# A change to a kernel

A Trainium2 kernel in raw Bass. Each change is traced through the code before it is run; then its result is given, and at the end why.

## The inputs

From the reference program:

~~~python
D_MODEL = 1024
BATCH = 1
SEQ = 512
DEPTH = 1
N_GROUPS = 4
GROUP_WIDTH = D_MODEL // N_GROUPS
HEAD_DIM = 64
GROUP_HEADS = GROUP_WIDTH // HEAD_DIM
CONV_CH = GROUP_WIDTH
CONV_WIDTH = 3
NSA_HEADS = GROUP_HEADS
CMP_LEN = 32
CMP_STRIDE = 16
SLC_LEN = 64
N_SLC = 16
WINDOW = 512
CMP_HIDDEN = GROUP_WIDTH
MLA_HEADS = GROUP_HEADS
Q_LORA = 3 * GROUP_WIDTH // 4
KV_LORA = GROUP_WIDTH // 2
NOPE_DIM = HEAD_DIM
ROPE_DIM = HEAD_DIM // 2
V_DIM = HEAD_DIM
ROPE_THETA = 10000.0
SB_HEADS = GROUP_HEADS
N_BUCKETS = 32
MAX_DISTANCE = 128
D_FF = 4 * D_MODEL
Q_BLOCK = 128
EPS = 1e-6
A_SIZES = [CONV_CH] * 3
NSA_SIZES = [NSA_HEADS * HEAD_DIM] + [HEAD_DIM] * 6 + [3 * NSA_HEADS]
MLA_SIZES = [Q_LORA, KV_LORA, ROPE_DIM]
SB_SIZES = [SB_HEADS * HEAD_DIM] * 3
IN_SIZES = A_SIZES + NSA_SIZES + MLA_SIZES + SB_SIZES
IN_COLS = sum(IN_SIZES)
f32 = jnp.float32
RET_HEADS = 4
RET_DK = 128
RET_DV = 256
RET_CHUNK = 128
GLA_HEADS = 4
GLA_DK = 128
GLA_DV = 256
GLA_RANK = 16
def setup_inputs(seed=0):
    out = dict(first_inputs(seed))
    for name, value in second_inputs(seed + 1).items():
        if name != "x":
            out[name + "_2"] = value
    return out
def setup_inputs(seed=0):
    import zlib
    import numpy as np
    out = dict(_drawn_inputs(seed))
    spreads = {}
    factors = {'conv_b': 3.803,
     'nsa_q_norm': 7.627,
     'nsa_k_norm': 7.966,
     'mla_q_a_norm': 5.567,
     'mla_kv_norm': 3.912,
     'mla_q_norm': 6.123,
     'mla_k_norm': 5.59,
     'norm2_w': 2.71,
     'ret_norm_w_2': 28.0,
     'ret_norm_b_2': 64.0,
     'gla_b_alpha_2': 13.322,
     'gla_norm_w_2': 27.656,
     'attn_sinks_2': 45.512,
     'rel_bias': 3.444,
     'out_norm_w': 3.502,
     'norm_mix_pre_2': 4.314,
     'norm_mix_post_2': 8.0,
     'norm_ffn_pre_2': 7.184,
     'norm_ffn_post_2': 8.0}
    for name, (base, spread) in spreads.items():
        noise = np.random.default_rng([zlib.crc32(name.encode()), seed]).standard_normal(out[name].shape)
        drawn = base * np.exp(spread * noise) if base else spread * noise
        out[name] = __import__('jax').numpy.asarray(drawn.astype(out[name].dtype))
    for name, factor in factors.items():
        out[name] = (out[name] * factor).astype(out[name].dtype)
    return out
~~~

## The kernel

This version passes the check below. Parts that the changes do not touch are left out, as marked.

~~~python
from contextlib import ExitStack
import numpy as np
import concourse.bass as bass
from concourse import mybir
ALU = mybir.AluOpType
ACT = mybir.ActivationFunctionType
F32 = mybir.dt.float32
F32R = mybir.dt.float32r
AX = mybir.AxisListType.X
P = 128
T = 512
NT = T // P
D = 1024
KD = D // P
# ... lines 15 to 18 left out
N_CMP = (T - CMP_LEN) // CMP_STRIDE + 1
NH = 4
HD = 64
# ... lines 22 to 25 left out
F2 = 2816 // P
HALF2 = F2 // 2
GC = 64
# ... lines 29 to 36 stand in the diff
    for name, n in (("norm1", 8), ("conv_w", 6), ("conv_b", 2), ("nsa_q", 1), ("nsa_k", 2), ("mla_qa", 2),
                    ("mla_kv", 1), ("mla_q", 1), ("mla_k", 1), ("out_norm", 8), ("norm2", 8), ("pos", 32),
                    ("pre", 8), ("post", 8), ("ret_w", 8), ("ret_b", 8), ("b_alpha", 4), ("gla_w", 8),
                    ("fpre", 8), ("fpost", 8), ("sinks", 16), ("head_of", 4)):
# ... lines 41 to 45 left out
def plan():
    order, slots = [], {}
# ... lines 48 to 50 left out
    def fm(name, src="h"):
        lin(name, "fm", 1, src)
    def together(names, src="h"):
        first = len(order)
        for name in names:
            fm(name, src)
        ends = order[first:]
        del order[first:]
        return (lambda k0, k1: ("fmk", tuple(names), src, k0, k1)), ends
    def quarters(name, src="h"):
# ... lines 61 to 68 left out
    def tm(name, ns, cols):
        return [lambda s=s: lin((name, "s", s), "tm", 1, name, cols, s, ns) for s in range(ns)]
    def sqs(key, n):
        return [("sq", key, c) for c in range(n)]
# ... lines 73 to 81 left out
        for i, step in enumerate(main):
# ... lines 83 to 86 left out
        for step in filler[n:]:
# ... lines 88 to 93 left out
    def F(name, src="h"):
        return lambda: fm(name, src)
    def run(steps):
        for step in steps:
            put(step)
# ... lines 99 to 106 left out
    part, ends = together(("kvc", "ksw"))
# ... lines 108 to 138 left out
    cut = len(sbs) - 7
# ... lines 140 to 148 left out
    part, ends = together([("wout", c) for c in range(3)])
# ... lines 150 to 156 left out
    part, ends = together([("up1", 0, c) for c in range(3)])
    run([part(0, KD)] + ends)
    for half in range(2):
# ... lines 160 to 171 left out
    part, ends = together([("rq", 0), ("rk", 0), ("rq", 1)])
# ... lines 173 to 197 left out
    run([F(("wk", c)) for c in range(2)] + tm("wv", 2, 256))
# ... lines 199 to 201 left out
    weave(attention([tuple(("swa", c, hf, qt) for hf in range(2)) for c in range(8) for qt in range(NT)]), filler)
    run(branch(2, [("swa_split", 0)]))
# ... lines 204 to 222 stand in the diff
N_SLOTS = sum(n for _, n in SLOTS.values())
WHOLE = [SLOTS[s[1]][0] for s in ORDER if s[0] == "cmp_up"]
# ... lines 225 to 235 stand in the diff
lora mla_k mla_q mla_rot sb_sp sb_exp sb_a sb_pe conv_y y_ready p_conv hid_s hid x_ready ret_s ret_a ret_d ret_done sil
o_ready m_ready gla_v gla_s gla_kd gla_st gla_a gla_done prod gate_s merged merged_hl q_s swa_s ft lo_t table""".split()
class Counts:
    def __init__(self, known):
        self.known = known
# ... lines 241 to 243 left out
    def did(self, name, *key, by=1):
        self.n[name] = self.n.get(name, 0) + by
        assert (name, key) not in self.at, (name, key)
        self.at[(name, key)] = self.n[name]
        return self.sem[name], by
    def after(self, name, *key):
        v = self.at.get((name, key)) or self.known.get((name, key))
        assert v or not self.known, (name, key)
        return self.sem[name], v or 1
# ... lines 253 to 256 left out
def _program(ctx, nc, a, known):
    C = Counts(known)
    did, after = C.did, C.after
# ... lines 260 to 270 left out
    def sb(name, shape, dt=F32):
        return ctx.enter_context(nc.sbuf_tensor(name, shape, dt))
    bank = [ctx.enter_context(nc.psum_tensor(f"bank{b}", [P, 512], F32)) for b in range(8)]
    x_sb = sb("x_sb", [P, KD, T])
    h_hi, h_lo = sb("h_hi", [P, KD, T], F32R), sb("h_lo", [P, KD, T], F32R)
# ... lines 276 to 278 left out
    ones = sb("ones", [P, P])
    ident = sb("ident", [P, P])
    sq = sb("sq", [P, 2, T])
    sq_sum = sb("sq_sum", [P, T])
    rstd_t = sb("rstd_t", [P, 3, T])
    tmp = sb("tmp", [P, 2, T])
    att_l = sb("att_l_t", [P, 4, T])
# ... lines 286 to 289 left out
    r_h = sb("r_h", [P, T])
    area = ExitStack()
    def sa(name, shape, dt=F32):
        return area.enter_context(nc.sbuf_tensor(name, shape, dt))
# ... lines 294 to 306 left out
    part = ExitStack()
    def sp_(name, shape, dt=F32):
        return part.enter_context(nc.sbuf_tensor(name, shape, dt))
# ... lines 310 to 317 left out
    def sm_(name, shape, dt=F32):
        return mla_first.enter_context(nc.sbuf_tensor(name, shape, dt))
# ... lines 320 to 330 left out
    def sn(name, shape, dt=F32):
        return nsa.enter_context(nc.sbuf_tensor(name, shape, dt))
# ... lines 333 to 342 left out
    cmp_s = sn("cmp_s_t", [P, 4, NT, NH])
# ... lines 344 to 354 left out
    merged = sa("merged_t", [P, KD, T])
# ... lines 356 to 359 left out
    def si(name, shape, dt=F32):
        return inner.enter_context(nc.sbuf_tensor(name, shape, dt))
# ... lines 362 to 366 left out
    def sg(name, shape, dt=F32):
        return fp.enter_context(nc.sbuf_tensor(name, shape, dt))
# ... lines 369 to 385 left out
    wv = si("wv", [P, NT, 256])
    alibi = si("alibi", [P, 16, 256])
    swa_o = wq
    inner.close()
    m_hl = [si("m_hi", [P, KD, T], F32R), si("m_lo", [P, KD, T], F32R)]
    inner.close()
# ... lines 392 to 398 stand in the diff
    def col(name, c=0, n=1, parts=P):
        return par[0:parts, PCOL[name] + c:PCOL[name] + c + n]
    tenants = {}
    n_tenants = [0] * 8
    def full(name):
        b, k = tenants[name]
        return C.sem[f"bank_full{b}"], k + 1
    def evacuated(name):
        b, k = tenants[name]
        return C.sem[f"bank_free{b}"], k + 1
    def release(name):
        return C.sem[f"bank_free{tenants[name][0]}"], 1
    def ps(name):
        return bank[tenants[name][0]]
    slot_done = {}
    def ev(name):
        return ("bank", name)
    norms = {
        "n1": ([x_sb[:, c] for c in range(KD)], P, T, ones, 1 / D, "eps", [("x", c // 2) for c in range(KD)]),
        "n2": ([x_sb[:, c] for c in range(KD)], P, T, ones, 1 / D, "eps", [ev(("wout", c)) for c in range(KD)]),
        "pre": ([x_sb[:, c] for c in range(KD)], P, T, ones, 1 / D, "eps",
                [ev(("down1", 1, c)) for c in range(KD)]),
# ... lines 421 to 427 stand in the diff
        "nq0": ([nq[:, 0]], P, T, ones64, 1.0, "eps*64", [ev("nq0")]),
        "nq1": ([nq[:, 1]], P, T, ones64, 1.0, "eps*64", [ev("nq1")]),
        "kcmp": ([cmp_k[:, 0, 0:N_CMP]], P, N_CMP, ones64, 1 / HD, "eps", [ev("cmp_k")]),
        "cq": ([cq[:, c] for c in range(2)], P, T, ones, 1 / 192, "eps", [ev("cq0"), ev("cqr")]),
        "ckv": ([ckv[:]], P, T, ones, 1 / P, "eps", [ev("ckv")]),
# ... lines 433 to 440 left out
    for g in range(4):
        srcs = ([ev(("ab", c)) for c in range(2)] if g == 0 else
# ... lines 443 to 447 left out
    for step in ORDER:
# ... lines 449 to 453 left out
    sq_use = {}
    for step in ORDER:
        if step[0] == "sq":
            sq_use[step[1:]] = len(sq_use)
    sq_uses = list(sq_use)
    def rstd(key):
        _, parts, cols, *_ = norms[key]
# ... lines 461 to 466 stand in the diff
        elif w[0] == "ev":
            eng.wait_ge(*after(w[1], *w[2:]))
        else:
            eng.wait_ge(C.sem[f"x_in{w[1]}"], 16)
# ... lines 471 to 492 left out
        _, c, hf, qt = u
# ... lines 494 to 509 left out
    SB_OFF = [0, 512, 896, 1152]
# ... lines 511 to 513 left out
    def _(pe):
        filled = list(range(8))
        def take(name):
            b = filled.pop(0)
            if n_tenants[b]:
                pe.wait_ge(C.sem[f"bank_free{b}"], n_tenants[b])
            tenants[name] = (b, n_tenants[b])
            n_tenants[b] += 1
            return bank[b]
        def fill(name, ins, keep=False):
            b = tenants[name][0]
            ins.then_inc(C.sem[f"bank_full{b}"], 1)
            if not keep:
                filled.append(b)
# ... lines 528 to 533 left out
        def mm(out, lhs, rhs, start, stop, **kw):
            return pe.matmul(out, lhs, rhs, start=start, stop=stop, **kw)
# ... lines 536 to 541 left out
        def slot_free(i, ins=None, name=None):
            if name is not None:
                slot_done[i] = full(name)
            else:
                ins.then_inc(*did("slot_used", i))
# ... lines 547 to 554 stand in the diff
                rhs = sq[0:parts, sq_use[(key, 0)] % 2, 0:cols]
            elif n_src == KD:
                pe.wait_ge(*after("sq_v", key, KD - 2))
                mm(out[:], one[:], sq_sum[:], True, False)
                pe.wait_ge(*after("sq_s", key, KD - 1))
                fill(("ms", key), mm(out[:], one[:], sq[:, sq_use[(key, KD - 1)] % 2], False, True))
# ... lines 561 to 571 left out
        seen_h, chunks_seen = "n1", set()
        for step in ORDER:
            stage = step[0]
            if stage == "bias_tables":
                pe.wait_ge(C.sem["misc_in"], 16 * N_MISC)
                pe.wait_ge(*after("bcast_v"))
# ... lines 578 to 580 left out
            elif stage == "norm":
                ms(step[1], len(norms[step[1]][0]))
            elif stage == "r_cols":
                key = step[1]
                pe.wait_ge(*after("rstd", key))
                out = take(("r_cols", key))
                for t in range(NT):
# ... lines 588 to 604 stand in the diff
            elif stage == "fmk":
                _, names, src, k0, k1 = step
                for name in names:
                    if k0 == 0:
                        slot_ready(SLOTS[name][0])
                        take(name)
                xh, xl = lin_src[src]
                blocks = [(k, name) for k in range(k0, min(k1, KD - 2)) for name in names]
                blocks += [(k, name) for name in names for k in range(max(k0, KD - 2), k1)]
                for k, name in blocks:
                    i = SLOTS[name][0]
                    wsl = slice(k * P, (k + 1) * P)
                    wh, wl = w_hi[:, RING[i], wsl], w_lo[:, RING[i], wsl]
                    if src == "h" and ("h_ready", seen_h, k) not in chunks_seen:
                        pe.wait_ge(*after("h_hi", seen_h, k))
                        mm(ps(name)[:], wh, xh[:, k], k == 0, False)
                        mm(ps(name)[:], wl, xh[:, k], False, False)
                        x_chunk_ready(src, name, k)
                        last = mm(ps(name)[:], wh, xl[:, k], False, k == KD - 1)
                    else:
                        x_chunk_ready(src, name, k)
                        last = mm3(ps(name)[:], wh, wl, xh[:, k], xl[:, k], k == 0, k == KD - 1)
                    if k == KD - 1:
                        fill(name, last)
# ... lines 629 to 642 left out
            elif stage == "tm":
                _, slot, name, cols, s, ns = step
# ... lines 645 to 925 left out
    def _(act):
# ... lines 927 to 935 left out
        def chain(ins):
            ins.then_inc(C.sem["s_chain"], 1)
            C.n["s_chain"] = C.n.get("s_chain", 0) + 1
            act.wait_ge(C.sem["s_chain"], C.n["s_chain"])
        def copy_out(name, dst, src_ap, scale=1.0):
            act.wait_ge(*full(name))
            act.activation(dst, src_ap, ACT.Copy, scale=scale).then_inc(*release(name))
        def sq_free(key, c):
# ... lines 944 to 960 stand in the diff
            functions("exp_ln")
            act.wait_ge(*full(("ms", key)))
# ... lines 963 to 965 left out
            if key == "n1":
                act.wait_ge(*after("table", "eps"))
            e = EPS_COL[eps]
            act.activation(rstd(key), ps(("ms", key))[0:parts, 0:cols], ACT.Ln, scale=scale,
                           bias=epst[0:parts, e:e + 1]).then_inc(*release(("ms", key)))
            act.wait_ge(*evacuated(("ms", key)))
            act.activation(rstd(key), rstd(key), ACT.Exp, scale=-0.5).then_inc(*did("rstd", key))
# ... lines 973 to 978 left out
        for step in ORDER:
# ... lines 980 to 987 left out
                for h in range(NH):
                    copy_out(("toep", h), toep[:, h], ps(("toep", h))[:])
# ... lines 990 to 999 stand in the diff
                square(*step[1:])
            elif stage == "fm":
# ... lines 1002 to 1032 left out
                elif key == "up1":
                    _, half, c = name
                    n = half * HALF1 + c
                    act.wait_ge(*full(name))
                    if n == 0:
                        act.wait_ge(*after("h_ready", "n2", KD - 1))
# ... lines 1039 to 1042 left out
                    act.activation(r1[:, n % 2], r1[:, n % 2], ACT.Square).then_inc(*did("hid_s", name))
# ... lines 1044 to 1052 left out
                elif key in ("rg", "gg"):
# ... lines 1054 to 1059 left out
                    act.activation(sig[:, n % 2], ps(name)[:], ACT.Sigmoid).then_inc(*did("gate_s", name))
# ... lines 1061 to 1063 left out
                elif key == "gate":
# ... lines 1065 to 1069 left out
                    act.activation(sig[:, n % 2], ps(name)[:], ACT.Sigmoid).then_inc(*release(name))
# ... lines 1071 to 1074 left out
                elif name == "kvc":
                    act.wait_ge(*evacuated(name))
                    act.dma_start(kv_raw[HD:P, 0, 0:T - 1], kv_raw[0:HD, 0, 1:T]).then_inc(C.sem["kv_in"], 16)
                    act.dma_start(kv_raw[0:HD, 1], att_l[HD:P, 0]).then_inc(C.sem["kv_in"], 16)
                elif key == "wk":
                    if name[1] == 0:
                        act.wait_ge(*after("o_ready", 1, KD - 1))
                    copy_out(name, wk[:, name[1]], ps(name)[:])
# ... lines 1083 to 1096 stand in the diff
                    continue
                if name == ("rv", 0):
                    act.wait_ge(*full(("down1", 1, KD - 1)))
# ... lines 1100 to 1102 left out
                for t in range(NT):
                    if name == "v1":
                        if t == 0:
                            act.wait_ge(*evacuated(("r_cols", "n1")))
# ... lines 1107 to 1111 left out
                if name == "v1":
                    act.wait_ge(*evacuated(("v1", NT - 1)))
                    act.activation(gates[:], v1[:, :, 384:396], ACT.Exp, scale=-1.0).then_inc(*did("cmp_s", "g"))
            elif stage == "cmp_down":
                copy_out("cmp_k", cmp_k[:, 0, 0:N_CMP], ps("cmp_k")[:, 0:N_CMP])
            elif stage == "cmp_up":
# ... lines 1118 to 1122 left out
                act.activation(cmp_t[rows], ps(("cmp_u", kv))[rows, 0:256], ACT.Exp,
                               scale=-1.0).then_inc(*did("cmp_s", kv))
# ... lines 1125 to 1135 left out
            elif stage == "cmp_scores":
                act.wait_ge(*after("cmp_v", "l"))
# ... lines 1138 to 1233 left out
    def _(dve):
        def chain(ins):
            ins.then_inc(C.sem["v_chain"], 1)
            C.n["v_chain"] = C.n.get("v_chain", 0) + 1
            dve.wait_ge(C.sem["v_chain"], C.n["v_chain"])
        def own(name, *key):
            dve.wait_ge(*after(name, *key))
        def split(t, hi, lo, *event):
            chain(dve.tensor_copy(hi, t))
            dve.tensor_tensor(lo, t, hi.bitcast(F32), ALU.subtract).then_inc(*did(*event))
# ... lines 1244 to 1255 stand in the diff
                    own("sq_v", key, c - 1)
                dve.tensor_tensor(sq_sum[0:parts, 0:cols], b[0] if c == 1 else sq_sum[0:parts, 0:cols], b[1],
                                  ALU.add).then_inc(*did("sq_v", key, c))
        def scaled(key, dst, src, w, parts=P):
            return dve.scalar_tensor_tensor(out=dst, in0=src, scalar=w, in1=rstd(key), op0=ALU.mult, op1=ALU.mult)
        for i, v in enumerate(EPS_VAL):
            ins = dve.memset(epst[:, i:i + 1], v)
        ins.then_inc(*did("table", "eps"))
        dve.memset(ones[:], 1.0).then_inc(*did("ones_set"))
# ... lines 1265 to 1268 left out
        dve.memset(rb[N_BUCKETS:N_BUCKETS + 1, :], NEG).then_inc(*did("bcast_v"))
        last_h = None
        for step in ORDER:
            stage = step[0]
            if stage == "bias_tables":
                dve.memset(y[:, 5:8], 0.0).then_inc(*did("zeros"))
                for n, (c0, w) in enumerate(TAB):
                    dve.wait_ge(*full(("tab", n)))
                    dve.tensor_copy(tab[:, c0:c0 + w], ps(("tab", n))[0:NH, 0:w]).then_inc(*release(("tab", n)))
            elif stage == "sq":
# ... lines 1279 to 1284 stand in the diff
                   .then_inc(*did("h_ready", key, c))
            elif stage == "r_cols":
                key = step[1]
                dve.wait_ge(*full(("r_cols", key)))
                dve.tensor_copy(r_col[:, 0:NT], ps(("r_cols", key))[:, 0:NT]).then_inc(*release(("r_cols", key)))
            elif stage in ("apply_h", "y_out"):
                key = step[1] if stage == "apply_h" else "y"
                if last_h is not None:
                    dve.wait_ge(*full(last_h))
                chunks = range(KD) if stage == "apply_h" else (2 * step[1], 2 * step[1] + 1)
# ... lines 1295 to 1302 stand in the diff
                    scaled(nk, tmp[:, c % 2], src, w).then_inc(*did(*event))
                    return event
                own("rstd", nk)
                event = normed(chunks[0])
                for c in chunks:
                    t = tmp[:, c % 2]
                    own(*event)
                    dve.tensor_copy(h_hi[:, c], t).then_inc(*did("h_hi", key, c))
# ... lines 1311 to 1313 left out
                    dve.tensor_tensor(h_lo[:, c], t, h_hi[:, c].bitcast(F32), ALU.subtract)\
                       .then_inc(*did("h_ready", key, c))
                own("h_ready", key, chunks[-1])
            elif stage == "fm":
# ... lines 1318 to 1321 left out
                if name == "kvc":
# ... lines 1323 to 1326 left out
                    dve.tensor_tensor(att_l[HD:P, 0], ps(name)[HD:P, :], r_h[HD:P], ALU.mult).then_inc(*release(name))
                    dve.wait_ge(*evacuated(name))
                elif name in ("ksw", "nq0", "nq1", "cq0", "ckv", "sk0", "sk1"):
# ... lines 1330 to 1332 left out
                    dve.tensor_tensor(dst, ps(name)[:], r_h[:], ALU.mult).then_inc(*release(name))
                    dve.wait_ge(*evacuated(name))
                elif name in ("sq0", "sq1"):
                    dve.wait_ge(*full(name))
                    dve.scalar_tensor_tensor(out=s_qk[:, int(name[2])], in0=ps(name)[:], scalar=HD ** -0.5, in1=r_h[:],
                                             op0=ALU.mult, op1=ALU.mult).then_inc(*release(name))
                    dve.wait_ge(*evacuated(name))
                elif name == "cqr":
# ... lines 1341 to 1343 left out
                    dve.tensor_tensor(kr[HD:QKD, 0], ps(name)[HD:QKD, :], r_h[HD:QKD], ALU.mult).then_inc(*release(name))
                    dve.wait_ge(*evacuated(name))
                elif key in ("ac", "au", "ab"):
# ... lines 1347 to 1349 left out
                    if key == "ac":
                        if c == 0:
                            chain(dve.memset(conv_t[:], 0.0))
                        ins = dve.tensor_tensor(conv_t[:, 1, 2:2 + T], ps(name)[:], r_h[:], ALU.mult)
                    elif key == "au":
                        ins = dve.tensor_tensor(v, ps(name)[:], conv_t[:, 1, 2:2 + T], ALU.mult)
                    else:
                        own("conv_y", c)
                        ins = dve.tensor_tensor(y[:, c], ps(name)[:], conv_t[:, 1, 2:2 + T], ALU.mult)
                    ins.then_inc(*release(name))
                    dve.wait_ge(*evacuated(name))
                elif key == "wout":
# ... lines 1362 to 1364 left out
                    dve.wait_ge(*full(name))
                    dve.tensor_tensor(x_sb[:, c], ps(name)[:], x_sb[:, c], ALU.add).then_inc(*release(name))
                elif key == "wout2":
                    c = name[1]
                    dve.wait_ge(*full(name))
                    dve.tensor_copy(merged[:, c], ps(name)[:]).then_inc(*release(name))
                elif key == "up1":
                    _, half, c = name
                    own("hid_s", name)
                    if half == 1 and c == 0:
                        dve.wait_ge(*full(("down1", 0, KD - 1)))
                    if half == 0 and c == 0:
                        dve.wait_ge(*full(("wout", KD - 1)))
                    split(r1[:, (half * HALF1 + c) % 2], hid1[0][:, c], hid1[1][:, c], "hid", "down1", half, c)
                elif key in ("rg", "gg"):
# ... lines 1380 to 1382 left out
                    dve.tensor_tensor(silu[:, e], ps(name)[:], sig[:, n % 2], ALU.mult).then_inc(*release(name))
                    dve.wait_ge(*evacuated(name))
                elif key == "br":
# ... lines 1386 to 1389 left out
                    t = merged[:, m] if b == 0 else tmp[:, n % 2]
                    ins = dve.tensor_tensor(t, ps(name)[:], sig[:, n % 2], ALU.mult)
                    ins.then_inc(*release(name))
                    dve.wait_ge(*evacuated(name))
                    if b:
# ... lines 1395 to 1400 stand in the diff
                    own("gate_s", ("fg", half, c))
# ... lines 1402 to 1409 stand in the diff
                    dve.wait_ge(*evacuated(name))
                    split(t, hid2[0][:, c], hid2[1][:, c], "hid", "down2", half, c)
            elif stage == "tm" and step[4] < step[5] - 1:
                continue
            elif stage == "tm" and step[2] == "v1":
# ... lines 1415 to 1417 left out
                dve.reciprocal(gates[:], gates[:]).then_inc(*did("gate_v"))
# ... lines 1419 to 1421 left out
            elif stage == "down":
# ... lines 1423 to 1425 left out
                if name[0] == "down1" or name[1] == 1:
# ... lines 1427 to 1429 left out
                    dve.tensor_tensor(dst, ps(nm)[:], dst, ALU.add).then_inc(*release(nm))
                else:
                    dve.tensor_copy(f_acc[:, o], ps(nm)[:]).then_inc(*release(nm))
            elif stage == "cmp_x":
# ... lines 1434 to 1438 left out
                cols = slice(512 * kv, 512 * kv + 512)
                t = cmp_x[:, cols].rearrange("p (j n) -> p j n", n=32)
                chain(dve.memset(cmp_x[:, cols], 0.0))
                for half in range(2):
                    ins = dve.tensor_tensor(t[:, 8 * half:8 * half + 8, 0:N_CMP],
                                            v4[:, :, 0, half:half + N_CMP],
                                            pos[:, 8 * half:8 * half + 8, None].to_broadcast([P, 8, N_CMP]), ALU.add)
                ins.then_inc(*did("cmpx", kv))
                own("cmpx", kv)
            elif stage == "nsa_apply" and step[1] == "ksw":
                own("rstd", "ksw")
                rs = rstd("ksw")
                for dst, p0 in ((kw_d, HD), (ks_d, 0)):
                    ins = dve.scalar_tensor_tensor(out=dst[p0:p0 + HD], in0=ks_d[p0:p0 + HD], scalar=col("nsa_k", 1)[p0:p0 + HD],
# ... lines 1453 to 1512 left out
                dve.tensor_tensor(p3, p3, bc(0), ALU.subtract).then_inc(*did("cmp_v", "l"))
# ... lines 1514 to 1519 left out
                dve.tensor_tensor(p3, p3, bc(3), ALU.mult).then_inc(*did("cmp_v", "p"))
# ... lines 1521 to 1543 left out
                        dve.tensor_scalar(sm[:, 1:2], sm[:, 0:1], -1.0, None, ALU.mult).then_inc(*did("att_n", u))
# ... lines 1545 to 1558 left out
                        dve.tensor_scalar(L, L, sm[:, 3:4], None, ALU.mult).then_inc(*did("att_p", u))
# ... lines 1560 to 1564 left out
            elif stage == "mla_lora":
                own("rstd", "cq")
                for c in range(2):
                    ins = scaled("cq", cq[:, c], cq[:, c], col("mla_qa", c))
# ... lines 1569 to 1599 left out
            elif stage == "sb_scores":
                _, pair, kt = step
                w = T - kt * P
                for h in (2 * pair, 2 * pair + 1):
# ... lines 1604 to 1607 left out
                    sp = sb_sp[:, h % 2, SB_OFF[kt]:SB_OFF[kt] + w]
# ... lines 1609 to 1637 left out
            elif stage in ("ret_out", "gla_out"):
# ... lines 1639 to 1644 left out
                for e in range(2):
# ... lines 1646 to 1648 left out
                    ins = scaled(key, t, src, col("ret_w" if ret else "gla_w", c))
                    ins.then_inc(*did("ret_done" if ret else "gla_done", h, e))
                    own("ret_done" if ret else "gla_done", h, e)
                    if ret:
                        ins = dve.scalar_tensor_tensor(out=t, in0=t, scalar=col("ret_b", c), in1=silu[:, e],
                                                       op0=ALU.add, op1=ALU.mult)
                    else:
                        ins = dve.tensor_tensor(t, t, silu[:, e], ALU.mult)
# ... lines 1657 to 1662 left out
            elif stage == "gla_decay":
# ... lines 1664 to 1667 left out
                dve.tensor_scalar(g_eb, ps(("gz", h))[:], col("b_alpha", h), 0.0, ALU.add, ALU.min)\
                   .then_inc(*release(("gz", h)))
# ... lines 1670 to 1690 left out
            elif stage == "gla_turn":
                h = step[1]
                dve.wait_ge(*full(("ga_s", h)))
                dve.tensor_tensor(ga_m, ps(("ga_s", h))[:].rearrange("p (m i) -> p m i", m=NT),
                                  gmask[:, None, :].to_broadcast([P, NT, P]), ALU.mult).then_inc(*release(("ga_s", h)))
            elif stage == "gla_chunks":
                h = step[1]
                for n in range(NGC - 1):
                    dve.wait_ge(*full(("kv", h, n)))
                    src = ps(("kv", h, n))[:, 0:256]
                    if n == 0:
                        ins = dve.tensor_copy(g_st[:, 0], src)
                    else:
                        dve.wait_ge(*evacuated(("kv", h, n - 1)))
                        a_n = g_eb[:, (n + 1) * GC - 1:(n + 1) * GC]
# ... lines 1706 to 1739 stand in the diff
            w = [col("conv_w", 2 * k + c) for k in range(3)]
            pool.tensor_tensor(v, v, r_h[:], ALU.mult).then_inc(*did("p_conv", c, 0))
            pool.wait_ge(*after("p_conv", c, 0))
            pool.tensor_scalar(yc, v, w[2], col("conv_b", c), ALU.mult, ALU.add).then_inc(*did("p_conv", c, 1))
            for k in (1, 0):
                pool.tensor_scalar(t, conv_t[:, 0, k:k + T], w[k], None, ALU.mult).then_inc(*did("p_conv", c, 2, k))
                pool.wait_ge(*after("p_conv", c, 2, k))
                pool.tensor_tensor(yc, yc, t, ALU.add).then_inc(*did("p_conv", c, 3, k))
# ... lines 1748 to 1755 stand in the diff
            if n >= SPL:
                pool.wait_ge(*slot_done[SPLIT[n - SPL]])
            hi, lo, raw = w_hi[:, RING[i]], w_lo[:, RING[i]], w_raw[:, n % RAW]
# ... lines 1759 to 1765 stand in the diff
            sp.dma_start(w_raw[:, i], a["w"][i]).then_inc(C.sem[f"w_landed{i}"], 16)
        for g in range(4):
            sp.dma_start(x_sb[:, 2 * g:2 * g + 2], a["x"][:, 2 * g:2 * g + 2]).then_inc(C.sem[f"x_in{g}"], 16)
        for step in ORDER:
            stage = step[0]
            name = step[1]
            if stage in ("fm", "tm", "cmp_up") or (stage == "down" and step[3] == 0):
                first, count = SLOTS[name]
                for i in range(first, first + count):
                    if i in WHOLE:
                        u = WHOLE.index(i)
                        if u >= NW:
                            sp.wait_ge(*slot_done[WHOLE[u - NW]])
                        sp.dma_start(u_raw[u % NW], a["w"][i]).then_inc(C.sem[f"u_landed{u % NW}"], 16)
                        continue
                    n = SPLIT.index(i)
                    if n >= RAW:
                        sp.wait_ge(*after("w_lo", SPLIT[n - RAW]))
                    if n >= FIRST_LOADS:
                        sp.dma_start(w_raw[:, n % RAW], a["w"][i]).then_inc(C.sem[f"w_landed{n % RAW}"], 16)
            if name == (("rv", 0), "s", 0):
                sp.wait_ge(*full(("down1", 1, KD - 1)))
                sp.dma_start(decay[:], a["decay"]).then_inc(C.sem["late_in"], 16)
            if name == ("br", 0, 2):
                sp.wait_ge(*after("o_ready", 0, KD - 1))
                sp.wait_ge(C.sem["late_in"], 16)
                for t, src in ((wa2, "wa2"), (gscan, "gscan"), (gmask, "gmask")):
                    sp.dma_start(t[:], a[src]).then_inc(C.sem["late_in"], 16)
                sp.wait_ge(C.sem["late_in"], 16 * 4)
            if stage == "tm" and name == ("wv", "s", 1):
                sp.wait_ge(*full(("gla_o", 3, 1)))
                sp.wait_ge(*after("o_ready", 1, KD - 1))
# ... lines 1798 to 1805 stand in the diff
N_CONST = 1
N_MISC = 2
# ... lines 1808 to 1853 left out
def _weights(v):
# ... lines 1855 to 1857 left out
    ab, ac, au, nq, kc, vc, ks, vs, kw, vw, ng, cq, ckv, kr, sq, sk, sv = [
# ... lines 1859 to 1873 left out
    for half in range(2):
# ... lines 1875 to 1881 left out
    rq, rk, rv, rg, gq, gk, gv, gg, ga, sq, sk, sv, gate = [w2[:, at[i]:at[i + 1]] for i in range(len(sizes))]
# ... lines 1883 to 1893 left out
    sq = sq.reshape(D, 16, HD)[:, pairs].reshape(D, 1024)
# ... lines 1895 to 1909 left out
    for half in range(2):
# ... lines 1911 to 1920 left out
def _params(v):
    f = v["x"].dtype
    cols = lambda w: np.pad(w, (0, -len(w) % P)).reshape(-1, P).T
    twice = lambda w: np.concatenate([w, w])[:, None]
    pos = v["cmp_pos"][0].reshape(2, 16, P)
    parts = [cols(v["norm1_w"][0]),
# ... lines 1927 to 1936 left out
    return np.ascontiguousarray(np.concatenate(parts, axis=1).astype(f))
# ... lines 1938 to 1971 left out
~~~

## The check

Each version is built for the chip and then run in the instruction-level simulator with its race detector on. The run must end, and the outputs must be finite and agree with the reference within bounds. A version can fail by a data race, a semaphore race, a deadlock, NaN or inf, wrong values, a read of memory that it has not written, or a refusal by the build. The simulator fills memory that was never written with NaN and refuses most reads of bytes that still belong to an earlier tile.

## Change 1, to the kernel above

~~~diff
--- before.py
+++ after.py
@@ -29,8 +29,6 @@
 NGC = T // GC
 RAW = 3
 SPL = 3
-POOLED = (4, 7)
-POOLED_ORDER = (0, 1, 2, 4, 3, 5, 7, 6)
 PCOL = {}
 def _columns():
     at = 0
@@ -204,19 +202,18 @@
     for c in range(KD):
         run([F(("wout2", c), "m"), ("sq", "post", c)])
     order.append(("norm", "post"))
-    for c in POOLED_ORDER:
-        run([("residual", "post", c), ("sq", "fpre", c)])
-    order.append(("norm", "fpre"))
-    order.append(("apply_h", "fpre", "fpre"))
+    for c in range(KD):
+        run([("residual", "post", c), ("u", "fpre", c)])
     part, ends = together([("fg", 0, 0), ("fu", 0, 0), ("fg", 0, 1)])
-    run([part(0, KD)] + ends + [F(("fu", 0, 1))])
+    alone, end = together([("fu", 0, 1)])
+    run([part(0, KD)] + sqs("fpre", KD) + [alone(0, KD), ("norm", "fpre")] + ends + end)
     for half in range(2):
         for c in range(2 * (half == 0), HALF2):
             fm(("fg", half, c))
             fm(("fu", half, c))
         down(("down2", half), HALF2, "fpost")
     order.append(("norm", "fpost"))
-    for c in POOLED_ORDER:
+    for c in range(KD):
         order.append(("residual", "fpost", c))
     return order, slots
 ORDER, SLOTS = plan()
@@ -225,11 +222,10 @@
 SPLIT = [i for i in range(N_SLOTS) if i not in WHOLE]
 RING = {i: n % SPL for n, i in enumerate(SPLIT)}
 NW = 3
-UNNORMED = ("n1",)
+UNNORMED = ("n1", "fpre")
 FIRST_LOADS = 2
 TOGETHER = {name for step in ORDER if step[0] == "fmk" for name in step[1]}
-PE_SUM = ("fpre",)
-U_WEIGHT = {"n1": "norm1"}
+U_WEIGHT = {"n1": "norm1", "fpre": "fpre"}
 SEMAPHORES = """x_in0 x_in1 x_in2 x_in3 x_back ones_set r_cols mask_in mixer_in kv_in ksw_in kr_in zeros table_out sq_pe const_in wqb_in misc_in late_in bias_in y_out
 w_hi w_lo slot_used v_chain s_chain sq_s sq_v rstd rstd_used ms_lo
 h_t h_hi h_ready x_pool p_chain bias_v bcast_v gate_v nsa_v cmpx cmp_s cmp_v att_l att_n att_exp att_p att_tr att_done
@@ -392,7 +388,7 @@
     mixers.close()
     f_acc = merged
     hid2 = [si("hid2_hi", [P, HALF2, T], F32R), si("hid2_lo", [P, HALF2, T], F32R)]
-    sig2 = si("sig2", [P, 2, T])
+    sig2, sig_g = si("sig2", [P, 2, T]), si("sig_g", [P, 2, T])
     inner.close()
     area.close()
     lin_src = {"h": (h_hi, h_lo), "o": o_hl, "m": m_hl}
@@ -421,7 +417,7 @@
         "post": ([merged[:, c] for c in range(KD)], P, T, ones, 1 / D, "eps",
                  [ev(("wout2", c)) for c in range(KD)]),
         "fpre": ([x_sb[:, c] for c in range(KD)], P, T, ones, 1 / D, "eps",
-                 [("ev", "x_pool" if c in POOLED else "x_ready", "post", c) for c in range(KD)]),
+                 [("ev", "x_ready", "post", c) for c in range(KD)]),
         "fpost": ([f_acc[:, c] for c in range(KD)], P, T, ones, 1 / D, "eps",
                   [ev(("down2", 1, c)) for c in range(KD)]),
         "ksw": ([ks_d], P, T, ones64, 1 / HD, "eps", [ev("ksw")]),
@@ -461,6 +457,15 @@
         if key in UNNORMED:
             return r_h[0:parts, 0:cols]
         return rstd_t[0:parts, ring_at[key] % 3, 0:cols]
+    def h_free(eng, key):
+        last = None
+        for step in ORDER[:ORDER.index(("u", key, 0))]:
+            if step[0] == "fm" and step[2] == "h":
+                last = step[1]
+            elif step[0] == "tm":
+                last = (step[2], NT - 1)
+        if last is not None:
+            eng.wait_ge(*full(last))
     def wait_src(eng, w):
         if w[0] == "bank":
             eng.wait_ge(*evacuated(w[1]))
@@ -547,8 +552,6 @@
                 slot_done[i] = after("slot_used", i)
         def ms(key, n_src):
             srcs, parts, cols, one, *_ = norms[key]
-            if key in PE_SUM:
-                return
             out = take(("ms", key))
             if n_src == 1:
                 pe.wait_ge(*after("sq_s", key, 0))
@@ -588,17 +591,7 @@
                     last = mm(out[:, t:t + 1], r_h[0:1, t * P:(t + 1) * P], ones[0:1, 0:1], True, True,
                               skip_group_check=True)
                 fill(("r_cols", key), last)
-            elif stage == "sq" and step[1] in PE_SUM:
-                _, key, c = step
-                first, final = c == POOLED_ORDER[0], c == POOLED_ORDER[-1]
-                out = take(("ms", key)) if first else ps(("ms", key))
-                pe.wait_ge(*after("sq_s", key, c))
-                ins = mm(out[:], ones[:], sq[:, sq_use[(key, c)] % 2], first, final)
-                if final:
-                    fill(("ms", key), ins)
-                else:
-                    ins.then_inc(*did("sq_pe", key, c))
-            elif stage == "apply_h":
+            elif stage in ("apply_h", "u"):
                 seen_h = step[1]
             elif stage == "y_out":
                 seen_h = "y"
@@ -944,17 +937,20 @@
             u = sq_use[(key, c)]
             if u >= 2:
                 k2, c2 = sq_uses[u - 2]
-                if len(norms[k2][0]) == 1 or c2 == (POOLED_ORDER[-1] if k2 in PE_SUM else KD - 1):
+                if len(norms[k2][0]) == 1 or c2 == KD - 1:
                     act.wait_ge(*full(("ms", k2)))
-                elif k2 in PE_SUM:
-                    act.wait_ge(*after("sq_pe", k2, c2))
                 else:
                     act.wait_ge(*after("sq_v", k2, max(c2, 1)))
         def square(key, c):
             srcs, parts, cols, one, scale, eps, waits = norms[key]
-            wait_src(act, waits[c])
+            src = srcs[c]
+            if (key, c) == ("post", KD - 1):
+                act.wait_ge(*full(("wout2", c)))
+                src = ps(("wout2", c))[:]
+            else:
+                wait_src(act, waits[c])
             sq_free(key, c)
-            act.activation(sq[0:parts, sq_use[(key, c)] % 2, 0:cols], srcs[c], ACT.Square)\
+            act.activation(sq[0:parts, sq_use[(key, c)] % 2, 0:cols], src, ACT.Square)\
                .then_inc(*did("sq_s", key, c))
         def norm(key):
             srcs, parts, cols, one, scale, eps, waits = norms[key]
@@ -990,10 +986,12 @@
             elif stage == "u":
                 _, key, c = step
                 srcs, waits = norms[key][0], norms[key][6]
+                if c == 0:
+                    h_free(act, key)
                 wait_src(act, waits[c])
                 act.activation(h_hi[:, c], srcs[c], ACT.Copy, scale=col(U_WEIGHT[key], c))\
                    .then_inc(*did("h_hi", key, c))
-                if c == KD - 1:
+                if (key, c) == ("n1", KD - 1):
                     act.dma_start(onehot[:], a["onehot"]).then_inc(C.sem["misc_in"], 16)
                     act.dma_start(rb[0:N_BUCKETS, :], a["rel_bias"]).then_inc(C.sem["misc_in"], 16)
             elif stage == "sq":
@@ -1083,14 +1081,11 @@
                 elif key == "fg":
                     _, half, c = name
                     n = half * HALF2 + c
-                    act.wait_ge(*full(name))
-                    if n == 0:
-                        act.wait_ge(*full(("swa_o", 7)))
-                        act.wait_ge(*after("h_ready", "fpre", KD - 1))
+                    act.wait_ge(*evacuated(name))
                     if n >= 2:
                         act.wait_ge(*evacuated(("fu", (n - 2) // HALF2, (n - 2) % HALF2)))
                     functions("sigmoid")
-                    act.activation(sig2[:, n % 2], ps(name)[:], ACT.Sigmoid).then_inc(*did("gate_s", name))
+                    act.activation(sig_g[:, n % 2], sig2[:, n % 2], ACT.Sigmoid).then_inc(*did("gate_s", name))
             elif stage == "tm":
                 _, _, name, _, s, ns = step
                 if s < ns - 1:
@@ -1244,12 +1239,12 @@
             own(*event)
         def squares(key, c):
             srcs, parts, cols, *_ = norms[key]
-            if 0 < c < KD - 1 and key not in PE_SUM:
+            if 0 < c < KD - 1:
                 own("sq_s", key, c)
                 b = [sq[0:parts, sq_use[(key, x)] % 2, 0:cols] for x in (c - 1, c)]
                 if c == 1:
                     for k2 in reversed(norm_order[:norm_at[key]]):
-                        if len(norms[k2][0]) > 1 and k2 not in PE_SUM:
+                        if len(norms[k2][0]) > 1:
                             dve.wait_ge(*full(("ms", k2)))
                             break
                 else:
@@ -1279,6 +1274,9 @@
                 squares(*step[1:])
             elif stage == "u":
                 _, key, c = step
+                if c == 0:
+                    h_free(dve, key)
+                wait_src(dve, norms[key][6][c])
                 own("h_hi", key, c)
                 dve.scalar_tensor_tensor(out=h_lo[:, c], in0=norms[key][0][c], scalar=col(U_WEIGHT[key], c),
                                          in1=h_hi[:, c].bitcast(F32), op0=ALU.mult, op1=ALU.subtract)\
@@ -1295,8 +1293,6 @@
                 nk = step[1] if stage == "apply_h" else ("y", step[1])
                 def normed(c):
                     src, w = (y[:, c], col("out_norm", c)) if key == "y" else (x_sb[:, c], col(step[2], c))
-                    if key == "fpre" and c in POOLED:
-                        dve.wait_ge(*after("x_pool", "post", c))
                     if c - 2 >= chunks[0]:
                         own("h_ready", key, c - 2)
                     event = ("rstd_used", nk) if c == chunks[-1] else ("h_t", key, c)
@@ -1395,6 +1391,14 @@
                         chain(dve.tensor_tensor(merged[:, m], merged[:, m], t, ALU.add))
                     if b == 2:
                         split(merged[:, m], m_hl[0][:, m], m_hl[1][:, m], "m_ready", m)
+                elif key == "fg":
+                    _, half, c = name
+                    n = half * HALF2 + c
+                    if n == 0:
+                        own("rstd", "fpre")
+                    dve.wait_ge(*full(name))
+                    dve.tensor_tensor(sig2[:, n % 2], ps(name)[:], r_h[:], ALU.mult).then_inc(*release(name))
+                    dve.wait_ge(*evacuated(name))
                 elif key == "fu":
                     _, half, c = name
                     n = half * HALF2 + c
@@ -1402,8 +1406,8 @@
                     if half == 1 and c == 0:
                         dve.wait_ge(*full(("down2", 0, KD - 1)))
                     s = sig2[:, n % 2]
-                    dve.tensor_tensor(s, ps(("fg", half, c))[:], s, ALU.mult).then_inc(*release(("fg", half, c)))
-                    dve.wait_ge(*evacuated(("fg", half, c)))
+                    chain(dve.tensor_tensor(s, s, sig_g[:, n % 2], ALU.mult))
+                    chain(dve.tensor_tensor(s, s, r_h[:], ALU.mult))
                     dve.wait_ge(*full(name))
                     t = tmp[:, n % 2]
                     dve.tensor_tensor(t, ps(name)[:], s, ALU.mult).then_inc(*release(name))
@@ -1706,34 +1710,23 @@
                         ins = dve.scalar_tensor_tensor(out=g_st[:, n], in0=g_st[:, n - 1], scalar=a_n, in1=src,
                                                        op0=ALU.mult, op1=ALU.add)
                     ins.then_inc(*release(("kv", h, n)))
-            elif stage == "residual" and step[2] not in POOLED:
+            elif stage == "residual":
                 _, key, c = step
                 own("rstd", key)
-                mine = [k for k in POOLED_ORDER if k not in POOLED]
-                n = mine.index(c)
-                if n >= 2:
-                    own("x_ready", key, mine[n - 2])
-                t = tmp[:, n % 2]
+                if c >= 2:
+                    own("x_ready", key, c - 2)
+                t = tmp[:, c % 2]
                 ins = scaled(key, t, merged[:, c], col(key, c))
-                if c == mine[-1]:
+                if c == KD - 1:
                     ins.then_inc(*did("rstd_used", key))
                     own("rstd_used", key)
                 else:
                     chain(ins)
                 dve.tensor_tensor(x_sb[:, c], x_sb[:, c], t, ALU.add).then_inc(*did("x_ready", key, c))
-                if c == mine[-1]:
+                if c == KD - 1:
                     own("x_ready", key, c)
     @block.gpsimd
     def _(pool):
-        def residual(key):
-            pool.wait_ge(*after("rstd", key))
-            for c in POOLED:
-                pool.tensor_tensor(sq_sum[:], merged[:, c], rstd(key), ALU.mult).then_inc(*did("p_chain", key, c, 0))
-                pool.wait_ge(*after("p_chain", key, c, 0))
-                pool.tensor_scalar(sq_sum[:], sq_sum[:], col(key, c), None, ALU.mult).then_inc(*did("p_chain", key, c, 1))
-                pool.wait_ge(*after("p_chain", key, c, 1))
-                pool.tensor_tensor(x_sb[:, c], x_sb[:, c], sq_sum[:], ALU.add).then_inc(*did("x_pool", key, c))
-                pool.wait_ge(*after("x_pool", key, c))
         def conv(c):
             pool.wait_ge(*evacuated(("au", c)))
             v, yc, t = conv_t[:, 0, 2:2 + T], conv_t[:, 1, 2:2 + T], y[:, c]
@@ -1748,8 +1741,6 @@
                 pool.wait_ge(*after("p_conv", c, 3, k))
             pool.tensor_tensor(yc, yc, r_h[:], ALU.mult).then_inc(*did("conv_y", c))
         for n, i in enumerate(SPLIT):
-            if i == SLOTS[("fg", 0, 1)][0] + 1:
-                residual("post")
             if i in (SLOTS[("ab", 0)][0] + 2, SLOTS[("ab", 1)][0] + 2):
                 conv(1 if i > SLOTS[("ab", 1)][0] else 0)
             pool.wait_ge(C.sem[f"w_landed{n % RAW}"], 16 * (n // RAW + 1))
@@ -1759,7 +1750,6 @@
             pool.tensor_scalar(hi, raw, 1.0, 0.0, ALU.mult, ALU.add).then_inc(*did("w_hi", i))
             pool.wait_ge(*after("w_hi", i))
             pool.tensor_tensor(lo, raw, hi.bitcast(F32), ALU.subtract).then_inc(*did("w_lo", i))
-        residual("fpost")
     @block.sync
     def _(sp):
         for i in range(FIRST_LOADS):
@@ -1798,8 +1788,8 @@
                 for c in range(8):
                     sp.dma_start(alibi[:, 2 * c:2 * c + 2], a["alibi"][:, 2 * c:2 * c + 2])\
                       .then_inc(C.sem[f"alibi_in{c}"], 16)
-        for c in POOLED_ORDER:
-            sp.wait_ge(*after("x_pool" if c in POOLED else "x_ready", "fpost", c))
+        for c in range(KD):
+            sp.wait_ge(*after("x_ready", "fpost", c))
             sp.dma_start(a["y"][:, c], x_sb[:, c]).then_inc(C.sem["y_out"], 16)
         sp.wait_ge(C.sem["y_out"], 16 * KD)
     return C.at
~~~

### Trace

1. Hunks in order.
- `POOLED` and `POOLED_ORDER` go.
- The plan replaces residual/sq/norm/`apply_h` of `fpre` by `("residual","post",c)` and `("u","fpre",c)`, then an fmk of three names, eight `sq`, an fmk of `("fu",0,1)`, `norm`, and the fm ends.
- `UNNORMED` and `U_WEIGHT` gain `fpre`; `PE_SUM` goes.
- `sig_g` [P,2,512] is added, 4096 bytes per partition.
- The `fpre` waits all become `x_ready`.
- `h_free` is added.
- PE loses its `sq` branch and sets `seen_h` on `u`.
- ACT's `sq_free` is simplified, and `square` reads PSUM for `("post",7)`.
- ACT `u` gains `h_free`; ACT `fg` reads `sig2` and writes `sig_g`.
- DVE `squares`, `u`, `fg`, `fu` and `residual` change.
- Pool loses `residual`; SP waits on `x_ready`.

2. Weight slots and ring. `SLOTS` order is still fg00, fu00, fg01, fu01, since `together` calls `fm` in that order. With SPL = 3, the first fmk holds three ring slots and fu01 reuses fg00's. Pool waits `slot_done[SPLIT[n - SPL]]`. Can that cycle? fg00 is filled inside the first fmk, which PE runs before `alone(0, KD)`, so the fourth split can proceed. SP meets the four `fm` steps in the same order as before. No cycle.

3. Banks. Number the takes: wout2 0..7 are 1..8, ms post is 9, fg00 10, fu00 11, fg01 12, fu01 13, ms fpre 14. With eight banks in fill order, take 14 gets the bank of take 6, wout2 5, which DVE has already released. DVE at fg00 does `own("rstd", "fpre")`, which needs ACT's norm, which needs `full(("ms", key))`; PE reaches that without needing fg00 released. There is no deadlock.

4. h_hi and h_lo rewritten by `u`. Old readers are PE matmuls on src "h", and DVE's `h_lo` subtraction, whose `h_ready` PE waits for. `h_free` takes the last fm with `step[2] == "h"` or the last tm before `("u", key, 0)` and waits its fill. MATMULs complete in program order by the Trainium skill's TensorE page, so one fill covers the earlier ones. For n1, printed on the same path, no earlier reader appears and `last` stays None. ACT writes h_hi[:, c] after `x_ready`; DVE waits `own("h_hi", key, c)` before h_lo. PE waits `after("h_hi", seen_h, k)` with `seen_h` now "fpre". Ordered.

5. Squares of fpre. ACT c = 0 waits `sq_v` of (post,6); c = 1 waits full ms post; c = 2 waits `sq_v` (fpre,1), since max(0,1) = 1; c = 7 waits `sq_v` (fpre,5). DVE adds at c = 1..6, each after `own("sq_s", key, c)`; at c = 1 it first waits full ms post, so `sq_sum` is free. PE `ms` waits `sq_v` 6 and `sq_s` 7. Pool's use of `sq_sum` is gone together with its waits. Counts agree.

6. r_h rewritten. The fpre rstd goes to `r_h`. Earlier readers are the n1 consumers on DVE, Pool `conv` and PE r_cols; DVE takes `own("conv_y", c)` and all these precede the x_ready and sq chain that ACT's Ln waits on. The ring wait in lines 963 to 965 and the `ring_at` computation are left out, so nothing is concluded from them.

7. Gate arithmetic and its buffers. DVE fg: `sig2 = ps*r_h`, release. ACT waits `evacuated(name)` and writes sig_g = sigmoid(sig2), then `gate_s`. DVE fu: `own("gate_s", ...)`, s = s*sig_g, chained, s = s*r_h, chained, then times the fu bank. The result is g·sigmoid(g)·r·u, the right value.
Trip n = 2: ACT waits evacuated fu of n = 0, whose release follows the chained read of sig_g[0]. DVE's new write of sig2[0] comes after its own evacuated wait for fu 0. Trip n = 21 uses slot 1 the same way.
First writes: sig2 after full fg00, which lies behind all earlier PE work and, through h_hi, earlier ACT work; sig_g after that. The removed `full(("swa_o", 7))` wait is thereby covered. The region is reused area; its total cannot be formed.

8. Residuals. c = 0: own rstd post, scaled, chain, add. c = 2: `own("x_ready", key, 0)`. c = 7: rstd_used, then own x_ready 7. Does merged[:, 7] have a completed writer? ACT no longer waits evacuated wout2 7, so rstd post does not carry it; but DVE chains on later instructions of its strict FIFO before c = 7, and the Trainium skill's VectorE page reports the stale read gone with one intervening op. SP then waits x_ready fpost per chunk, and Pool writes no x chunk any more. Closed.

9. `square("post", 7)`. ACT: `act.wait_ge(*full(("wout2", c)))`, `src = ps(("wout2", c))[:]`, Square over [P, 512]. DVE at fm wout2 7: `dve.wait_ge(*full(name))`, then `dve.tensor_copy(merged[:, c], ps(name)[:]).then_inc(*release(name))`. Same bank, all four quadrants, same 2 KiB. What orders the two reads?
ACT's remaining wait is `sq_free(post,7)`, sq_v (post,5), which DVE signals before the wout2 6 copy. DVE's copy comes after its sq post 6 work, which needs only `sq_s` 6. After that, both engines hang on the same `bank_full` increment. Neither waits for the other: the former `wait_src` with `evacuated(("wout2", 7))` put the Square behind the copy, and it is bypassed for exactly this chunk.
The Trainium skill's PSUM page says that two engines reading one bank and quadrant at once collide, ScalarE read with VectorE read included, with an error and wrong data. The accesses are unordered, and about 512 elements long on each side, so overlap is the ordinary timing.

10. Does PE overwrite this bank under ACT? `release` comes from DVE alone, yet PE's `ms("post")` waits `after("sq_s", key, KD - 1)` before any later tenant, so PE's write comes after ACT's read. Only the two reads are unordered.

11. Weighing. Slots, banks, squares, r_h, gates and residuals close on printed lines. The ACT and DVE reads of wout2 7's bank stay unordered and begin on one semaphore event. As two reads of equal data they do no harm to values in a plain memory model, so the doubt is whether the detector counts read against read. The chip's rule does, so the forecast is a PSUM bank conflict, met at the end of wout2.

Verdict before the run: it fails with a data race (chance of passing: 40 in 100).

### Result

The version deadlocked.

~~~text
DeadlockException: Deadlock detected!
simulate(): machine quiescent with 20 timeline(s) still parked — deadlock:
  core 0 I-10119: parked on SemWait { wait: SyncWait { sync_type: semaphore, id: 144, ant_name: Some("att_n"), wait_mode: sem_ge_imm, wait_value: Some(47), wait_reg: None }, receive_overhead_ns: 8 }
  core 0 I-12233: parked on SemWait { wait: SyncWait { sync_type: semaphore, id: 132, ant_name: Some("h_hi"), wait_mode: sem_ge_imm, wait_value: Some(17), wait_reg: None }, receive_overhead_ns: 7 }
  core 0 I-1460: parked on SemWait { wait: SyncWait { sync_type: semaphore, id: 210, ant_name: Some("bank_free5"), wait_mode: sem_ge_imm, wait_value: Some(22), wait_reg: None }, receive_overhead_ns: 29 }
[cut]
~~~

## Trying a fix

The printed part of the message shows a wait for `h_hi` at 17, one for `att_n` at 47 and one for `bank_free5` at 22; the rest is cut. `did` numbers increments as the blocks are built, and ACT's block is built before DVE's. ACT's `u` steps now take `h_hi` 1 to 8 for `n1` and 9 to 16 for `fpre`, so DVE's first `y_out` chunk is numbered 17. At run time it arrives as increment 9, long before `fpre`. Its waiter never passes; likely it is DVE itself in the left-out lines after the copy, which would leave the other two waits stuck behind it. Adding `fpre` to the `u` steps set this off. A repair must keep ACT's late increments out of DVE's count. A separate semaphore does so at the source; `sq_pe`, now unused in printed code, can give its place.

~~~diff
--- before.py
+++ after.py
@@ -227,5 +227,6 @@
 TOGETHER = {name for step in ORDER if step[0] == "fmk" for name in step[1]}
 U_WEIGHT = {"n1": "norm1", "fpre": "fpre"}
-SEMAPHORES = """x_in0 x_in1 x_in2 x_in3 x_back ones_set r_cols mask_in mixer_in kv_in ksw_in kr_in zeros table_out sq_pe const_in wqb_in misc_in late_in bias_in y_out
+HI_SEM = {"fpre": "u_hi"}
+SEMAPHORES = """x_in0 x_in1 x_in2 x_in3 x_back ones_set r_cols mask_in mixer_in kv_in ksw_in kr_in zeros table_out u_hi const_in wqb_in misc_in late_in bias_in y_out
 w_hi w_lo slot_used v_chain s_chain sq_s sq_v rstd rstd_used ms_lo
 h_t h_hi h_ready x_pool p_chain bias_v bcast_v gate_v nsa_v cmpx cmp_s cmp_v att_l att_n att_exp att_p att_tr att_done
@@ -610,5 +611,5 @@
                     wh, wl = w_hi[:, RING[i], wsl], w_lo[:, RING[i], wsl]
                     if src == "h" and ("h_ready", seen_h, k) not in chunks_seen:
-                        pe.wait_ge(*after("h_hi", seen_h, k))
+                        pe.wait_ge(*after(HI_SEM.get(seen_h, "h_hi"), seen_h, k))
                         mm(ps(name)[:], wh, xh[:, k], k == 0, False)
                         mm(ps(name)[:], wl, xh[:, k], False, False)
@@ -991,5 +992,5 @@
                 wait_src(act, waits[c])
                 act.activation(h_hi[:, c], srcs[c], ACT.Copy, scale=col(U_WEIGHT[key], c))\
-                   .then_inc(*did("h_hi", key, c))
+                   .then_inc(*did(HI_SEM.get(key, "h_hi"), key, c))
                 if (key, c) == ("n1", KD - 1):
                     act.dma_start(onehot[:], a["onehot"]).then_inc(C.sem["misc_in"], 16)
@@ -1278,5 +1279,5 @@
                     h_free(dve, key)
                 wait_src(dve, norms[key][6][c])
-                own("h_hi", key, c)
+                own(HI_SEM.get(key, "h_hi"), key, c)
                 dve.scalar_tensor_tensor(out=h_lo[:, c], in0=norms[key][0][c], scalar=col(U_WEIGHT[key], c),
                                          in1=h_hi[:, c].bitcast(F32), op0=ALU.mult, op1=ALU.subtract)\
~~~

DVE's first `y` chunk becomes `h_hi` 9 again, matching arrival, and the `fpre` chunks count 1 to 8 on `u_hi`, incremented by ACT alone. The semaphore total stays the same. A left-out line that names `h_hi` with `fpre`, or still names `sq_pe`, would stop the build. The first fault also hid the whole tail: the two unordered reads of the `wout2` 7 bank, and the reused area under `sig_g`. Reads of equal data probably pass the detector, so success is likelier than not. Chance of passing: 77 in 100.

The patched version failed with a data race.

~~~text
PsumBankConflict: PSUM bank conflict (core 0): Activation READ(bank2) and the earlier DVE READ(bank2) both use PSUM bank 2, partitions 0-31, and nothing orders them: the earlier instruction is DVE instruction #1202 and engine Activation is only synchronized with DVE instructions through #1200. Two engines may not access one 2048-byte PSUM bank within the same 32-partition quadrant at the same time, reads included and whether or not their bytes overlap (here partitions 0-127 on DVE and 0-127 on Activation): the bank is one single-ported RAM per partition and the hardware does not arbitrate. On trn2 the NEFF runs to completion and NRT reports TRAINIUM_NC_ERROR_TYPE_PSUM_COLLISION (NRT_EXEC_COMPLETED_WITH_ERR, code 1004), a colliding read can return corrupted data and a colliding Activation or DVE write is mostly dropped; measured for every pairing of a PE write, an Activation read or write and a DVE read or write in one block, clean across quadrants and across banks. Order the two with a semaphore wait, or put them on different banks. (neuron-cc's scheduler fences such pairs, in a pass
~~~

### A second try, on top of the first

The first cause and patch hold: the run gets past `y` and meets a second fault that the deadlock hid, the one that step 9 of the trace found. ACT reads bank 2 after DVE instruction #1202 on it and is synchronized only through #1200. Counting back, #1202 is the copy of `wout2` 7, #1201 the `sq_sum` addition for square 6, and #1200 the copy of `wout2` 6, which ACT awaited through `evacuated` before square 6. For square 7 the new branch in `square` waits only for `full(("wout2", c))`, as the copy does. The message counts two reads as a conflict too. A repair has to order this pair. Restoring the wait in ACT would undo the direct read; making DVE wait for `sq_s` of `("post", 7)` before its copy keeps it, and puts the bank's release after both reads.

~~~diff
--- before.py
+++ after.py
@@ -1365,4 +1365,6 @@
                     c = name[1]
                     dve.wait_ge(*full(name))
+                    if c == KD - 1:
+                        own("sq_s", "post", c)
                     dve.tensor_copy(merged[:, c], ps(name)[:]).then_inc(*release(name))
                 elif key == "up1":
~~~

Square 7 needs only the full bank and `sq_v` of `("post", 5)`, which DVE signals before it reaches this copy, so the new wait closes no cycle. ACT's read then ends before DVE's begins, and the release follows both. The residual still reads `merged[:, 7]` after chained DVE instructions. What remains is the unseen tail: `fpre` squares, the new gate path and `sig_g` in reused space. The trace's counts for these agree, so a pass is likely. Chance of passing: 83 in 100.

The patched version passed the check.

The pass confirms both patches together: `h_hi` no longer mixes ACT's late increments with DVE's, and the two reads of the `("wout2", 7)` bank are ordered; nothing was run on a chip. It cures both faults. It gives up only the overlap of DVE's last `wout2` copy with ACT's Square. `h_hi` still has two writers, ACT for `n1`, safely first. The first try guessed at left-out lines for the waiter, which no run settles.

## Why change 1 failed

`Counts.did` numbers increments in build order, while a semaphore counts them in run order. Before the change the two agreed for `h_hi`: ACT raised it only for `n1`, which came first in both. A chip would hang too, since the awaited value is unreachable.

The second rule is that two engines' reads of one PSUM bank and quadrant need an order. Before the change `wait_src` with `evacuated(("wout2", 7))` put ACT's Square behind DVE's copy, and that Square read `merged[:, 7]`, not the bank.

The trace in hindsight. Step 4 went wrong. It quoted `after("h_hi", seen_h, k)` and closed with "Ordered", checking which event PE names but not the number behind it. Step 1 listed `UNNORMED` gaining `fpre`, yet no step counted `h_hi`.

Step 9 holds: once the deadlock was gone, the run stopped at exactly those two reads. Step 11's forecast of a bank conflict was therefore right about a real fault, but not about the one met first, since the deadlock came before `wout2` was reached. Its doubt whether read against read counts is settled: it does. In the patched version `own("sq_s", "post", c)` holds DVE's copy until ACT's Square is done.

Step 8 rested a same-engine read on a measured remark about one intervening operation, which is weak ground, though the check accepted the chained instructions there.

To carry over. When a change adds increments to a semaphore that two engines raise, and wait values are numbered engine by engine at build time, recount every wait value against the run order.
